# Hand-over of the hidden-tile split from the weight phase to the expert phase inside one shared block

A Trainium2 kernel in raw Bass, reviewed for correctness before it was run.

## The reference

~~~python
import jax
import jax.numpy as jnp
from jax import lax
import numpy as np
D_MODEL = 1024
BATCH = 1
SEQ = 512
DEPTH = 1
GRID_W = 64
CTX_LEN = 256
N_DIR = 2
N_MOD = 6
NORM_EPS = 1e-6
RWKV_HEAD = 64
RWKV_HEADS = 8
D_RWKV = RWKV_HEADS * RWKV_HEAD
LORA_W = 64
LORA_A = 64
LORA_G = 128
RWKV_COLS = 3 * D_RWKV + LORA_W + LORA_A + LORA_G
GN_EPS = 64e-5
MLSTM_HEADS = 4
MLSTM_DQK = 64
MLSTM_DV = 128
D_MLSTM_QK = MLSTM_HEADS * MLSTM_DQK
D_MLSTM = MLSTM_HEADS * MLSTM_DV
MLSTM_CHUNK = 64
IN_SIZES = (RWKV_COLS, 2 * D_MLSTM_QK, D_MLSTM, N_DIR * MLSTM_HEADS, N_DIR * MLSTM_HEADS, D_MLSTM, D_MODEL, D_MODEL)
IN_COLS = RWKV_COLS + 2 * D_MLSTM_QK + 2 * D_MLSTM + 2 * N_DIR * MLSTM_HEADS + 2 * D_MODEL
PEER_HEADS = 8
N_KEYS = 128
N_EXPERTS = N_KEYS * N_KEYS
PEER_TOPK = 16
PEER_QDIM = 256
KEY_DIM = PEER_QDIM // 2
PEER_BLOCK = 128
kernel_name = "hybrid_rwkv7_mlstm_peer_dit_layer"
def split_sizes(z, sizes):
    return jnp.split(z, np.cumsum(sizes)[:-1].tolist(), axis=-1)
def rmsnorm(z, g):
    zf = z.astype(jnp.float32)
    y = zf * lax.rsqrt(jnp.mean(zf * zf, axis=-1, keepdims=True) + NORM_EPS)
    return y.astype(z.dtype) * g
def modulate(h, shift, scale):
    return h * (1.0 + scale) + shift
def centred_conv3(z, w, axis):
    n = z.shape[axis]
    pad = [(0, 0)] * z.ndim
    pad[axis] = (1, 1)
    zp = jnp.pad(z, pad)
    prev = lax.slice_in_dim(zp, 0, n, axis=axis)
    nxt = lax.slice_in_dim(zp, 2, n + 2, axis=axis)
    return w[0] * prev + w[1] * z + w[2] * nxt
def both_dirs(z):
    return jnp.stack([z, jnp.flip(z, axis=1)], axis=2)
def orient(z):
    return jnp.stack([z[:, :, 0], jnp.flip(z[:, :, 1], axis=1)], axis=2)
def rwkv_branch(feats, S0, lp, need_out):
    B, T, _ = feats.shape
    r, k, v, wd, ad, gd = split_sizes(feats.astype(jnp.float32), (D_RWKV, D_RWKV, D_RWKV, LORA_W, LORA_A, LORA_G))
    w_log = -jax.nn.softplus(-(lp["rwkv_w0"] + jnp.einsum("btr,zrc->btzc", jnp.tanh(wd), lp["rwkv_w_up"]))) - 0.5
    decay = jnp.exp(-jnp.exp(w_log))
    a = jax.nn.sigmoid(lp["rwkv_a0"] + jnp.einsum("btr,zrc->btzc", ad, lp["rwkv_a_up"]))
    kk = (k * lp["rwkv_k_k"]).reshape(B, T, RWKV_HEADS, RWKV_HEAD)
    kk = (kk / jnp.maximum(jnp.linalg.norm(kk, axis=-1, keepdims=True), 1e-12)).reshape(B, T, D_RWKV)
    k_eff = k[:, :, None] * (1.0 + (a - 1.0) * lp["rwkv_k_a"])
    def heads(z):
        return jnp.moveaxis(z.reshape(B, T, N_DIR, RWKV_HEADS, RWKV_HEAD), 1, 0)
    xs = (heads(orient(k_eff)), heads(both_dirs(v)), heads(orient(decay)), heads(both_dirs(kk)), heads(orient(a)))
    if need_out:
        xs = xs + (heads(both_dirs(r)),)
    def step(S, inp):
        k_t, v_t, w_t, kk_t, a_t = inp[:5]
        s_kk = jnp.einsum("...vk,...k->...v", S, kk_t)
        S = S * w_t[..., None, :] - s_kk[..., :, None] * (kk_t * a_t)[..., None, :] + v_t[..., :, None] * k_t[..., None, :]
        if need_out:
            return S, jnp.einsum("...vk,...k->...v", S, inp[5])
        return S, None
    S, out = lax.scan(step, S0, xs)
    if not need_out:
        return None, S
    out = orient(jnp.moveaxis(out, 0, 1))
    mu = jnp.mean(out, axis=-1, keepdims=True)
    var = jnp.mean((out - mu) ** 2, axis=-1, keepdims=True)
    ln_w = lp["rwkv_ln_w"].reshape(RWKV_HEADS, RWKV_HEAD)
    ln_b = lp["rwkv_ln_b"].reshape(RWKV_HEADS, RWKV_HEAD)
    gn = (out - mu) * lax.rsqrt(var + GN_EPS) * ln_w + ln_b
    rh = r.reshape(B, T, 1, RWKV_HEADS, RWKV_HEAD)
    kh = k_eff.reshape(B, T, N_DIR, RWKV_HEADS, RWKV_HEAD)
    vh = v.reshape(B, T, 1, RWKV_HEADS, RWKV_HEAD)
    bonus = jnp.sum(rh * kh * lp["rwkv_r_k"].reshape(RWKV_HEADS, RWKV_HEAD), axis=-1, keepdims=True) * vh
    y = jnp.sum(gn + bonus, axis=2).reshape(B, T, D_RWKV)
    g = jax.nn.sigmoid(gd) @ lp["rwkv_g_up"]
    return (y * g).astype(feats.dtype), S
def mlstm_branch(qk, v, i_pre, f_pre, o_pre, state0, lp, need_out):
    B, T, _ = v.shape
    H = MLSTM_HEADS
    nc = T // MLSTM_CHUNK
    q, k = jnp.split(jax.nn.silu(qk.astype(jnp.float32)), 2, axis=-1)
    q = both_dirs(q.reshape(B, T, H, MLSTM_DQK))
    k = both_dirs(k.reshape(B, T, H, MLSTM_DQK) * MLSTM_DQK ** -0.5)
    vv = both_dirs(v.astype(jnp.float32).reshape(B, T, H, MLSTM_DV))
    ig = orient(i_pre.astype(jnp.float32).reshape(B, T, N_DIR, H) + lp["mlstm_i_b"])
    lf = orient(jax.nn.log_sigmoid(f_pre.astype(jnp.float32).reshape(B, T, N_DIR, H) + lp["mlstm_f_b"]))
    def chunks(z):
        z = z.reshape((B, nc, MLSTM_CHUNK) + z.shape[2:])
        return jnp.moveaxis(jnp.moveaxis(z, 1, 0), 2, 4)
    causal = jnp.tril(jnp.ones((MLSTM_CHUNK, MLSTM_CHUNK), dtype=bool))
    def step(carry, inp):
        C, n, m = carry
        kc, vc, ic, fc = inp[:4]
        b = jnp.cumsum(fc, axis=-1)
        b_end = b[..., -1]
        g_end = b_end[..., None] - b + ic
        m_new = jnp.maximum(b_end + m, jnp.max(g_end, axis=-1))
        w_end = jnp.exp(g_end - m_new[..., None])
        keep = jnp.exp(b_end + m - m_new)
        C_new = keep[..., None, None] * C + jnp.einsum("...sv,...sd->...vd", vc * w_end[..., None], kc)
        n_new = keep[..., None] * n + jnp.einsum("...s,...sd->...d", w_end, kc)
        if not need_out:
            return (C_new, n_new, m_new), None
        qc = inp[4]
        log_d = jnp.where(causal, b[..., :, None] - b[..., None, :] + ic[..., None, :], -jnp.inf)
        inter = b + m[..., None]
        m_row = jnp.maximum(inter, jnp.max(log_d, axis=-1))
        s = jnp.einsum("...jd,...sd->...js", qc, kc) * jnp.exp(log_d - m_row[..., None])
        a_inter = jnp.exp(inter - m_row)
        num = jnp.einsum("...js,...sv->...jv", s, vc) + a_inter[..., None] * jnp.einsum("...vd,...jd->...jv", C, qc)
        den = jnp.sum(s, axis=-1) + a_inter * jnp.einsum("...d,...jd->...j", n, qc)
        h = num / jnp.maximum(jnp.abs(den), jnp.exp(-m_row))[..., None]
        return (C_new, n_new, m_new), h
    xs = (chunks(k), chunks(vv), chunks(ig), chunks(lf))
    if need_out:
        xs = xs + (chunks(q),)
    state, h = lax.scan(step, state0, xs)
    if not need_out:
        return None, state
    h = jnp.moveaxis(jnp.moveaxis(h, 4, 2), 0, 1).reshape(B, T, N_DIR, H, MLSTM_DV)
    h = orient(h)
    h = h * lax.rsqrt(jnp.mean(h * h, axis=-1, keepdims=True) + NORM_EPS) * lp["mlstm_norm_g"].reshape(H, MLSTM_DV)
    y = jnp.sum(h, axis=2).reshape(B, T, D_MLSTM) * jax.nn.sigmoid(o_pre.astype(jnp.float32))
    return y.astype(v.dtype), state
def token_mixer(P, rwkv_s0, mlstm_s0, lp, on_grid, need_out):
    B, T, _ = P.shape
    rw, qk, mv, ml_i, ml_f, ml_o, gate_a, gate_b = split_sizes(P, IN_SIZES)
    if on_grid:
        rows = T // GRID_W
        rw = centred_conv3(rw.reshape(B, rows, GRID_W, -1), lp["rwkv_conv"], 2).reshape(B, T, -1)
        def to_col(z):
            return z.reshape(B, rows, GRID_W, -1).transpose(0, 2, 1, 3)
        qk = centred_conv3(to_col(qk), lp["mlstm_conv"], 2).reshape(B, T, -1)
        mv, ml_i, ml_f, ml_o = [to_col(z).reshape(B, T, -1) for z in (mv, ml_i, ml_f, ml_o)]
    else:
        rw = centred_conv3(rw, lp["rwkv_conv"], 1)
        qk = centred_conv3(qk, lp["mlstm_conv"], 1)
    y_a, rwkv_s = rwkv_branch(rw, rwkv_s0, lp, need_out)
    y_b, mlstm_s = mlstm_branch(qk, mv, ml_i, ml_f, ml_o, mlstm_s0, lp, need_out)
    if not need_out:
        return None, rwkv_s, mlstm_s
    if on_grid:
        y_b = y_b.reshape(B, GRID_W, rows, -1).transpose(0, 2, 1, 3).reshape(B, T, -1)
    merged = jax.nn.sigmoid(gate_a) * (y_a @ lp["w_branch_a"]) + jax.nn.sigmoid(gate_b) * (y_b @ lp["w_branch_b"])
    return merged @ lp["w_out"], rwkv_s, mlstm_s
def peer_ffn(h, wq, keys, u, v):
    B, T, D = h.shape
    nb = (B * T) // PEER_BLOCK
    def block(hb):
        q = (hb @ wq).reshape(PEER_BLOCK, PEER_HEADS, 2, KEY_DIM)
        s = jnp.einsum("mhpd,hpkd->mhpk", q, keys).astype(jnp.float32)
        s1, i1 = lax.top_k(s[:, :, 0], PEER_TOPK)
        s2, i2 = lax.top_k(s[:, :, 1], PEER_TOPK)
        cand = (s1[..., :, None] + s2[..., None, :]).reshape(PEER_BLOCK, PEER_HEADS, PEER_TOPK * PEER_TOPK)
        sc, ci = lax.top_k(cand, PEER_TOPK)
        idx = (jnp.take_along_axis(i1, ci // PEER_TOPK, axis=-1) * N_KEYS
               + jnp.take_along_axis(i2, ci % PEER_TOPK, axis=-1)).reshape(PEER_BLOCK, -1)
        g = jax.nn.softmax(sc, axis=-1).reshape(PEER_BLOCK, -1)
        act = jax.nn.gelu(jnp.einsum("med,md->me", u[idx], hb), approximate=False)
        return jnp.einsum("me,med->md", (g * act).astype(hb.dtype), v[idx])
    return lax.map(block, h.reshape(nb, PEER_BLOCK, D)).reshape(B, T, D)
def setup_inputs(seed: int = 0) -> dict:
    key = jax.random.key(seed)
    ks = jax.random.split(key, 32)
    L = DEPTH
    def nrm(k, shape, s):
        return jax.random.normal(k, shape, jnp.float32) * s
    shift_init = jnp.array([0.25, 0.5, 0.25], jnp.float32)[None, :, None]
    return {
        "x": nrm(ks[0], (BATCH, SEQ, D_MODEL), 1.0),
        "c": nrm(ks[1], (BATCH, D_MODEL), 1.0),
        "ctx": nrm(ks[2], (BATCH, CTX_LEN, D_MODEL), 1.0),
        "c_ctx": nrm(ks[3], (D_MODEL,), 1.0),
        "ada_w": nrm(ks[4], (L, D_MODEL, N_MOD * D_MODEL), 0.3 * D_MODEL ** -0.5),
        "ada_b": nrm(ks[5], (L, N_MOD * D_MODEL), 0.02),
        "norm1_g": 1.0 + nrm(ks[6], (L, D_MODEL), 0.1),
        "w_in": nrm(ks[7], (L, D_MODEL, IN_COLS), D_MODEL ** -0.5),
        "rwkv_conv": shift_init + nrm(ks[8], (L, 3, RWKV_COLS), 0.05),
        "rwkv_w0": jax.random.uniform(ks[9], (L, N_DIR, D_RWKV), jnp.float32, minval=-6.0, maxval=1.0),
        "rwkv_w_up": nrm(ks[10], (L, N_DIR, LORA_W, D_RWKV), 0.5 * LORA_W ** -0.5),
        "rwkv_a0": nrm(ks[11], (L, N_DIR, D_RWKV), 0.5),
        "rwkv_a_up": nrm(ks[12], (L, N_DIR, LORA_A, D_RWKV), 0.5 * LORA_A ** -0.5),
        "rwkv_g_up": nrm(ks[13], (L, LORA_G, D_RWKV), LORA_G ** -0.5),
        "rwkv_k_k": 0.85 + nrm(ks[14], (L, D_RWKV), 0.05),
        "rwkv_k_a": 1.0 + nrm(ks[15], (L, D_RWKV), 0.05),
        "rwkv_r_k": nrm(ks[16], (L, D_RWKV), 0.1),
        "rwkv_ln_w": 1.0 + nrm(ks[17], (L, D_RWKV), 0.1),
        "rwkv_ln_b": nrm(ks[18], (L, D_RWKV), 0.01),
        "mlstm_conv": shift_init + nrm(ks[19], (L, 3, 2 * D_MLSTM_QK), 0.05),
        "mlstm_i_b": nrm(ks[20], (L, N_DIR, MLSTM_HEADS), 0.5),
        "mlstm_f_b": 3.0 + nrm(ks[21], (L, N_DIR, MLSTM_HEADS), 0.5),
        "mlstm_norm_g": 1.0 + nrm(ks[22], (L, D_MLSTM), 0.1),
        "w_branch_a": nrm(ks[23], (L, D_RWKV, D_MODEL), D_RWKV ** -0.5),
        "w_branch_b": nrm(ks[24], (L, D_MLSTM, D_MODEL), D_MLSTM ** -0.5),
        "w_out": nrm(ks[25], (L, D_MODEL, D_MODEL), D_MODEL ** -0.5),
        "norm2_g": 1.0 + nrm(ks[26], (L, D_MODEL), 0.1),
        "peer_wq": nrm(ks[27], (L, D_MODEL, PEER_HEADS * PEER_QDIM), D_MODEL ** -0.5),
        "peer_keys": nrm(ks[28], (L, PEER_HEADS, 2, N_KEYS, KEY_DIM), KEY_DIM ** -0.5),
        "peer_u": nrm(ks[29], (L, N_EXPERTS, D_MODEL), D_MODEL ** -0.5),
        "peer_v": nrm(ks[30], (L, N_EXPERTS, D_MODEL), PEER_HEADS ** -0.5),
        "final_g": 1.0 + nrm(ks[31], (D_MODEL,), 0.1),
    }
def reference(x, c, ctx, c_ctx, ada_w, ada_b, norm1_g, w_in, rwkv_conv, rwkv_w0, rwkv_w_up, rwkv_a0,
              rwkv_a_up, rwkv_g_up, rwkv_k_k, rwkv_k_a, rwkv_r_k, rwkv_ln_w, rwkv_ln_b, mlstm_conv,
              mlstm_i_b, mlstm_f_b, mlstm_norm_g, w_branch_a, w_branch_b, w_out, norm2_g, peer_wq,
              peer_keys, peer_u, peer_v, final_g):
    B = x.shape[0]
    silu_c = jax.nn.silu(c)
    silu_cc = jax.nn.silu(c_ctx)
    for i in range(DEPTH):
        last = i == DEPTH - 1
        lp = {
            "rwkv_conv": rwkv_conv[i], "rwkv_w0": rwkv_w0[i], "rwkv_w_up": rwkv_w_up[i],
            "rwkv_a0": rwkv_a0[i], "rwkv_a_up": rwkv_a_up[i], "rwkv_g_up": rwkv_g_up[i],
            "rwkv_k_k": rwkv_k_k[i], "rwkv_k_a": rwkv_k_a[i], "rwkv_r_k": rwkv_r_k[i],
            "rwkv_ln_w": rwkv_ln_w[i], "rwkv_ln_b": rwkv_ln_b[i], "mlstm_conv": mlstm_conv[i],
            "mlstm_i_b": mlstm_i_b[i], "mlstm_f_b": mlstm_f_b[i], "mlstm_norm_g": mlstm_norm_g[i],
            "w_branch_a": w_branch_a[i], "w_branch_b": w_branch_b[i], "w_out": w_out[i],
        }
        sh1, sc1, gt1, sh2, sc2, gt2 = [z[:, None] for z in jnp.split(silu_c @ ada_w[i] + ada_b[i], N_MOD, axis=-1)]
        csh1, csc1, cgt1, csh2, csc2, cgt2 = jnp.split(silu_cc @ ada_w[i] + ada_b[i], N_MOD, axis=-1)
        rwkv0 = jnp.zeros((B, N_DIR, RWKV_HEADS, RWKV_HEAD, RWKV_HEAD), jnp.float32)
        mlstm0 = (jnp.zeros((B, N_DIR, MLSTM_HEADS, MLSTM_DV, MLSTM_DQK), jnp.float32),
                  jnp.zeros((B, N_DIR, MLSTM_HEADS, MLSTM_DQK), jnp.float32),
                  jnp.zeros((B, N_DIR, MLSTM_HEADS), jnp.float32))
        hc = modulate(rmsnorm(ctx, norm1_g[i]), csh1, csc1)
        out_c, rwkv_s, mlstm_s = token_mixer(hc @ w_in[i], rwkv0, mlstm0, lp, False, not last)
        hx = modulate(rmsnorm(x, norm1_g[i]), sh1, sc1)
        out_x, _, _ = token_mixer(hx @ w_in[i], rwkv_s, mlstm_s, lp, True, True)
        x = x + gt1 * out_x
        x = x + gt2 * peer_ffn(modulate(rmsnorm(x, norm2_g[i]), sh2, sc2), peer_wq[i], peer_keys[i], peer_u[i], peer_v[i])
        if not last:
            ctx = ctx + cgt1 * out_c
            ctx = ctx + cgt2 * peer_ffn(modulate(rmsnorm(ctx, norm2_g[i]), csh2, csc2), peer_wq[i], peer_keys[i], peer_u[i], peer_v[i])
    return rmsnorm(x, final_g)
_drawn_inputs = setup_inputs
def setup_inputs(seed=0):
    import zlib
    import numpy as np
    out = dict(_drawn_inputs(seed))
    spreads = {}
    factors = {'c_ctx': 4.706,
     'ada_b': 3.251,
     'rwkv_w_up': 8.0,
     'rwkv_a0': 3.786,
     'rwkv_a_up': 4.893,
     'rwkv_k_k': 8.0,
     'rwkv_k_a': 8.0,
     'rwkv_r_k': 4.343,
     'rwkv_ln_w': 6.656,
     'rwkv_ln_b': 56.789,
     'mlstm_i_b': 64.0,
     'mlstm_f_b': 59.432,
     'mlstm_norm_g': 6.015,
     'norm2_g': 4.462}
    for name, (base, spread) in spreads.items():
        noise = np.random.default_rng([zlib.crc32(name.encode()), seed]).standard_normal(out[name].shape)
        drawn = base * np.exp(spread * noise) if base else spread * noise
        out[name] = jnp.asarray(drawn.astype(out[name].dtype))
    for name, factor in factors.items():
        out[name] = (out[name] * factor).astype(out[name].dtype)
    return out
~~~

## The kernel before

This version failed with a semaphore race:

~~~text
SemaphoreRace: Pool (I-11222) increments semaphore 156:hd_lo from 96 to 97 and is not ordered after SP (I-11920)'s wait for it >= 96, which can be met by DVE (I-9382) (incremented it to 96) and also by this update: on hardware the wait may pass after either.
~~~

Parts that the change does not touch are left out, as marked.

~~~python
from contextlib import ExitStack
import numpy as np
import concourse.bass as bass
from concourse import mybir
F32 = mybir.dt.float32
F32R = mybir.dt.float32r
U32 = mybir.dt.uint32
ALU = mybir.AluOpType
ACT = mybir.ActivationFunctionType
AX = mybir.AxisListType
P = 128
D = 1024
KT = D // P
TX, TC = 512, 256
GRID_W = 64
ROWS = TX // GRID_W
N_MOD = 6
NORM_EPS = 1e-6
NEG = -1e30
D_RWKV = 512
RW_TILES = 14
PAIRS = 4
C = 64
GN_EPS = 64e-5
DECAY = float(np.exp(-0.5))
MH = 4
DQK, DV = 64, 128
MC = 128
GROWS = 36
QK_TILES = 4
PH, NK, TOPK = 8, 128, 16
# ... lines 32 to 53 left out
class Buffers:
    def __init__(self):
        self.used = []
    def semaphore(self, nc, name):
        s = nc.alloc_semaphore(name)
# ... lines 59 to 64 left out
def alloc(nc, ctx, side="left"):
    def sb(name, shape, dt=F32):
        return ctx.enter_context(nc.sbuf_tensor(name, shape, dt, side=side))
    return sb
MOD_W = 512
MOD_TILES = N_MOD * D // MOD_W
MOD_FIRST = 2 * D // MOD_W
PER = MOD_W // P
LAG = 3
LATE = (MOD_TILES - MOD_FIRST) * PER
ORDER = (0, 2, 1)
R_TILE = 3
def phase_front(nc, a, b, h_dram):
    with ExitStack() as ctx:
        sb = alloc(nc, ctx)
        def sem(name):
            return b.semaphore(nc, name)
        def psum(name, shape):
            return ctx.enter_context(nc.psum_tensor(name, shape, F32))
# ... lines 84 to 413 left out
HALF_DECAY = 0.5 * DECAY
LEVELS = [2, 4, 8, 16, 32]
M_NEG1_ST, M_STRICT, M_NEG_INCL, M_INCL, M_OFF = 0, 1, 2, 3, 4
N_MASKS = 4 + len(LEVELS)
# ... lines 418 to 434 left out
def phase_rwkv_features(nc, a, b, f, T, tag):
    nch = T // C
    with ExitStack() as ctx:
        sb = alloc(nc, ctx)
        def sem(name):
            return b.semaphore(nc, name + tag)
# ... lines 441 to 447 left out
        ps = [ctx.enter_context(nc.psum_tensor(f"ps_rf{k}" + tag, [P, 512], F32)) for k in range(4)]
        ps_n = [ctx.enter_context(nc.psum_tensor(f"ps_rn{k}" + tag, [P, 512], F32)) for k in range(PAIRS)]
# ... lines 450 to 561 left out
def phase_rwkv_scan(nc, a, b, f, T, tag, need_out):
    nch = T // C
    with ExitStack() as ctx:
        sb = alloc(nc, ctx)
        def sem(name):
            return b.semaphore(nc, name + tag)
        def each(name, shape):
            return [sb(f"{name}{g}" + tag, shape) for g in range(2)]
        RW = (3 if need_out else 2) * C
        UN = RW - C
# ... lines 572 to 577 left out
        psw = [[ctx.enter_context(nc.psum_tensor(f"ps_rs{g}{k}" + tag, [P, 2, 512], F32)) for k in range(2)]
# ... lines 579 to 862 left out
O_TILES, PART = MH, 3
N_TILES = O_TILES + PART * KT + KT
class MergeWeights:
    def __init__(self, nc, ctx, a, b):
# ... lines 867 to 872 left out
        self.raw_in = [b.semaphore(nc, f"mg_raw{k}") for k in range(2)]
        self.w_hi, self.w_lo, self.w_mm, self.o_tanh = (b.semaphore(nc, f"mg_{n}") for n in ("w_hi_done", "w_lo_done",
# ... lines 875 to 883 left out
def phase_rwkv_output(nc, a, b, h_dram, mg):
    f = b.fX
    with ExitStack() as ctx:
        sb = alloc(nc, ctx)
        def sem(name):
            return b.semaphore(nc, name)
# ... lines 890 to 894 left out
        ps = [ctx.enter_context(nc.psum_tensor(f"ps_ro{k}", [P, TX], F32)) for k in range(8)]
# ... lines 896 to 1010 left out
NEG_M, INTER, FLOOR = 0, 1, 2
COL_C, COL_W, COL_INTER, COL_FLOOR = 0, 1, 2, 3
F_ROW = 64
LN_MAX = 85.0
UNITS = 2 * MH
V_ORDER = [(TX + n * MC) // MC for n in range(TC // MC)] + list(range(TX // MC))
V_LATE = 2
def phase_values(nc, a, b):
    T = TX + TC
    NCH = T // MC
    with ExitStack() as ctx:
        sb = alloc(nc, ctx)
        def sem(name):
            return b.semaphore(nc, name)
# ... lines 1025 to 1036 left out
        ps_x = ctx.enter_context(nc.psum_tensor("ps_gx", [P, TX], F32))
        ps_c = ctx.enter_context(nc.psum_tensor("ps_gc", [P, 512], F32))
        ps_v = [ctx.enter_context(nc.psum_tensor(f"ps_pv{k}", [P, 512], F32)) for k in range(2)]
        ps_t = [ctx.enter_context(nc.psum_tensor(f"ps_gt{k}", [P, 512], F32)) for k in range(2)]
# ... lines 1041 to 1166 left out
def phase_mlstm(nc, a, b):
    n_c, n_x = TC // MC, TX // MC
    HP = MH // 2
# ... lines 1170 to 1173 left out
    W = DV + 1
    FRESH = 2 * W
    with ExitStack() as ctx:
        sb = alloc(nc, ctx)
        def sem(name):
            return b.semaphore(nc, name)
# ... lines 1180 to 1190 left out
        LOW = 64
# ... lines 1192 to 1195 left out
        ps_s = [ctx.enter_context(nc.psum_tensor(f"ps_ms{k}", [P, 512], F32)) for k in range(2)]
        ps_e = [ctx.enter_context(nc.psum_tensor(f"ps_me{k}", [P, 512], F32)) for k in range(2)]
        ps_u = [ctx.enter_context(nc.psum_tensor(f"ps_mu{k}", [P, 512], F32)) for k in range(2)]
        ps_i = [ctx.enter_context(nc.psum_tensor(f"ps_mi{k}", [P, 512], F32)) for k in range(2)]
# ... lines 1200 to 1479 left out
class FirstQuery:
    def __init__(self, nc, ctx, b):
# ... lines 1482 to 1485 left out
        self.keys_in = b.semaphore(nc, "rt_keys")
        self.ring_in = [b.semaphore(nc, f"rt_ring{k}") for k in range(2)]
def phase_merge(nc, a, b, mg, first):
    with ExitStack() as ctx:
        sb = alloc(nc, ctx)
        def sem(name):
            return b.semaphore(nc, name)
# ... lines 1493 to 1500 left out
        ps = [ctx.enter_context(nc.psum_tensor(f"ps_mg{k}", [P, TX], F32)) for k in range(8)]
# ... lines 1502 to 1682 left out
TT = TX // P
LOW = -3.0e38
class Hidden:
    AHEAD = 4
    def __init__(self, nc, ctx, a, b, a_dram):
# ... lines 1688 to 1692 left out
        self.ps = [ctx.enter_context(nc.psum_tensor(f"ps_a{k}", [P, TX], F32)) for k in range(2)]
        self.raw_in = [nc.alloc_semaphore(f"hd_raw_in{k}") for k in range(2)]
        self.stored = [nc.alloc_semaphore(f"hd_stored{k}") for k in range(2)]
        self.w_stored = [nc.alloc_semaphore(f"w_stored{k}") for k in range(2)]
        self.hi, self.lo, self.mm, self.out = (nc.alloc_semaphore(f"hd_{n}") for n in ("hi", "lo", "mm", "out"))
# ... lines 1698 to 1724 left out
ROUTE_T, WEIGHT_T = 7, 16
def phase_route(nc, a, b, hidden, first):
    with ExitStack() as ctx:
        sb = alloc(nc, ctx)
        def sem(name):
            return b.semaphore(nc, name)
# ... lines 1731 to 1733 left out
        S = b.acc[:, 4:8].rearrange("p (h k) (t n) -> p h k t n", h=2, n=NK)
# ... lines 1735 to 1748 left out
        SC = sb("SC", [P, TT, PH, TOPK])
        weight = sb("slot_weight", [P, TT, PH * TOPK])
        total = sb("soft_total", [P, TT * PH])
        ps_q = [ctx.enter_context(nc.psum_tensor(f"ps_q{k}", [P, TX], F32)) for k in range(2)]
        ps_s = [ctx.enter_context(nc.psum_tensor(f"ps_sc{k}", [P, TT, NK], F32)) for k in range(2)]
# ... lines 1754 to 2033 left out
W_TOKENS = 64
W_BLOCKS = TX // W_TOKENS
def phase_weights(nc, a, b, hidden, w_dram, block):
    SUB = 4
    S = 4
    TURNS = 2
    BODY = TURNS * S * SUB
    LOOPS = W_TOKENS // BODY
    with ExitStack() as ctx:
        sb = alloc(nc, ctx)
        def sem(name):
            return b.semaphore(nc, name)
# ... lines 2046 to 2051 left out
        ps = [ctx.enter_context(nc.psum_tensor(f"ps_w{k}", [P, SUB, NK], F32)) for k in range(S)]
        small_in = sem("w_in")
        built, built_a, mm, evac = ([sem(f"w_{n}{k}") for k in range(S)] for n in ("built", "built_act", "mm", "evac"))
        dist = sem("w_dist")
        built_p, fetched, turn = sem("w_built_pool"), sem("w_fetched"), sem("w_turn")
        stored = hidden.w_stored
        n_outer = W_BLOCKS // 2
        steps = TURNS * S // 2
        def bodies(eng, body, after=None):
            with eng.Fori(0, n_outer) as o:
                for half in range(2):
                    with eng.Fori(0, LOOPS) as g:
                        body(o * (2 * BODY * LOOPS) + g * BODY + half * (BODY * LOOPS),
                             o * (2 * LOOPS) + g + half * LOOPS, half, g, o)
                    if after is not None:
                        after(o, half)
        def subs(step):
            return [((2 * step + k) % S, (2 * step + k) // S, (2 * step + k) * SUB) for k in range(2)]
        @block.sync
        def _(sp):
            sp.dma_start(iota, a["iota"]).then_inc(small_in, 16)
            for half in range(2):
                sp.sem_inc(stored[half], 16)
            def body(t0, n, half, g, o):
                for q in range(steps):
                    hidden.store(sp, n + ROUTE_T, q)
                    hidden.next_load(sp, n + ROUTE_T, q)
            def after(o, half):
                for s in range(S):
                    sp.wait_ge(evac[s], o * (2 * LOOPS * TURNS) + ((half + 1) * (LOOPS * TURNS) + 1))
                sp.dma_start(w_dram[o * 2 + half], wb[:, half]).then_inc(stored[half], 16)
            bodies(sp, body, after)
        @block.vector
        def _(v):
            v.wait_ge(small_in, 16)
            def body(t0, n, half, g, o):
                for q in range(steps):
                    for s, r, dt in subs(q):
                        v.wait_ge(mm[s], n * TURNS + (r + 1))
                        for k in range(SUB - 2):
                            v.tensor_scalar(oi[:, s, k], iota, b.slots[:, 0, bass.ds(t0 + (dt + k), 1)],
                                            b.slots[:, 2, bass.ds(t0 + (dt + k), 1)], ALU.is_equal, ALU.mult)
                        v.tensor_tensor(oj[:, s], iota.unsqueeze(1).to_broadcast([P, SUB, NK]),
                                        b.slots[:, 1, bass.ds(t0 + dt, SUB)].unsqueeze(2).to_broadcast([P, SUB, NK]),
                                        ALU.is_equal).then_inc(built[s], 1)
                    hidden.rest(v, n + (ROUTE_T + 1), q)
            bodies(v, body)
        @block.gpsimd
        def _(g_):
            g_.wait_ge(small_in, 16)
            g_.sem_inc(built_p, S)
            def body(t0, n, half, g, o):
                for q in range(steps):
                    for s, r, dt in subs(q):
                        g_.wait_ge(built_p, n * (TURNS * S) + (r * S + s + 1))
                        g_.sem_inc(turn, 1)
                        g_.tensor_copy(cur[:, s], b.slots[:, 0:3:2, bass.ds(t0 + (dt + SUB - 1), 1)].rearrange(
                            "p k o -> p (k o)")).then_inc(fetched, 1)
                        g_.wait_ge(fetched, n * (TURNS * S) + (r * S + s + 1))
                        g_.wait_ge(mm[s], n * TURNS + (r + 1))
                        g_.sem_inc(turn, 1)
                        g_.tensor_scalar(oi[:, s, SUB - 1], iota, cur[:, s, 0:1], cur[:, s, 1:2],
                                         ALU.is_equal, ALU.mult).then_inc(built_p, 1)
            bodies(g_, body)
        @block.tensor
        def _(pe):
            for s in range(S):
                pe.sem_inc(mm[s], 1)
            def body(t0, n, half, g, o):
                for q in range(steps):
                    hidden.multiply(pe, n + ROUTE_T, q)
                    for s, r, dt in subs(q):
                        pe.wait_ge(built[s], n * TURNS + (r + 1))
                        pe.wait_ge(built_a[s], n * TURNS + (r + 1))
                        pe.wait_ge(built_p, n * (TURNS * S) + (r * S + s + S + 1))
                        pe.wait_ge(evac[s], n * TURNS + (r + 1))
                        for k in range(SUB):
                            m = pe.matmul(ps[s][:, k, :], oi[:, s, k], oj[:, s, k], start=True, stop=True)
                        m.then_inc(mm[s], 1)
            bodies(pe, body)
        @block.scalar
        def _(act):
            def measure(t, s):
                act.activation(away[:, s], iota, ACT.Abs, bias=b.slots[:, 3, bass.ds(t, 1)]).then_inc(dist, 1)
            def build(t, s, turn_):
                act.wait_ge(dist, turn_ * S + (s + 1))
                act.activation(oi[:, s, SUB - 2], away[:, s], ACT.Relu, bias=b.slots[:, 2, bass.ds(t, 1)],
                               scale=b.slots[:, 4, bass.ds(t, 1)]).then_inc(built_a[s], 1)
            act.wait_ge(small_in, 16)
            for s in range(S):
                act.sem_inc(evac[s], 1)
                measure(s * SUB + (SUB - 2), s)
                build(s * SUB + (SUB - 2), s, 0)
            def body(t0, n, half, g, o):
                for q in range(steps):
                    hidden.gelu(act, n + ROUTE_T, q)
                    hidden.split(act, n + (ROUTE_T + 1), q)
                    for s, r, dt in subs(q):
                        t_next = t0 + (S * SUB + dt + SUB - 2)
                        measure(t_next, s)
                        act.wait_ge(mm[s], n * TURNS + (r + 2))
                        act.wait_ge(stored[half], o * 16 + 16)
                        act.activation(wb[:, half, :, bass.ds(g * BODY + dt, SUB)].rearrange("p j t -> p t j"),
                                       ps[s][:], ACT.Copy).then_inc(evac[s], 1)
                        build(t_next, s, n * TURNS + (r + 1))
            bodies(act, body)
def phase_experts(nc, a, b, hidden, w_dram, out, block):
    G = 4
    rounds = NK // G
    first_t = ROUTE_T + WEIGHT_T
    with ExitStack() as ctx:
        sb = alloc(nc, ctx)
        def sem(name):
            return b.semaphore(nc, name)
        v_raw = sb("v_raw", [P, G, D])
        vh, vl = sb("v_hi", [P, G, D], F32R), sb("v_lo", [P, G, D], F32R)
        wr = sb("w_ring", [P, 2, W_BLOCKS, 2, W_TOKENS])
        ga = sb("gated", [P, G, TX])
        gh, gl = sb("gated_hi", [P, G, TX], F32R), sb("gated_lo", [P, G, TX], F32R)
        fg = sb("final_g", [P, KT])
        rs = sb("fin_rs", [P, TX])
        sq = v_raw[:].rearrange("p g (h t) -> p (g h) t", t=TX)
        ps_y = [ctx.enter_context(nc.psum_tensor(f"ps_y{k}", [P, TX], F32)) for k in range(KT - 2)] + hidden.ps
        v_in, a_in = ([sem(f"ex_{n}{k}") for k in range(G)] for n in ("v_in", "a_in"))
        w_in = [sem(f"ex_w_in{k}") for k in range(2)]
        v_hi, v_lo, gated, g_hi, g_lo, y_mm = (sem(f"ex_{n}") for n in ("v_hi", "v_lo", "gated", "g_hi", "g_lo", "y_mm"))
        small_in, y_done, x_done, squared, added, summed, rooted, scaled, stored = (
            sem(f"fin_{n}") for n in ("in", "y", "x", "sq", "added", "sum", "root", "scaled", "stored"))
        w_src = w_dram.rearrange("n i j t -> i n j t")
        @block.sync
        def _(sp):
            def load_w(r, p):
                if not isinstance(r, int) or r:
                    sp.wait_ge(gated, r * G + (2 * p - 2))
                sp.dma_start(wr[:, p], w_src[:, :, bass.ds(r * G + 2 * p, 2), :]).then_inc(w_in[p], 16)
            def load_va(r, q):
                if not isinstance(r, int) or r:
                    sp.wait_ge(v_lo, r * G + (q - G + 1))
                sp.dma_start(v_raw[:, q], a["v"][r * G + q]).then_inc(v_in[q], 16)
                if not isinstance(r, int) or r:
                    sp.wait_ge(g_lo, r * G + (q - G + 1))
                else:
                    sp.wait_ge(hidden.stored[q % 2], (q // 2 + 2) * 16)
                sp.dma_start(ga[:, q], hidden.dram[r * G + q]).then_inc(a_in[q], 16)
            sp.dma_start(fg[:], a["final_g"]).then_inc(small_in, 16)
            for half in range(2):
                sp.wait_ge(hidden.w_stored[half], 16 * (W_BLOCKS // 2 + 1))
            for q in range(G):
                if q % 2 == 0:
                    load_w(0, q // 2)
                load_va(0, q)
            with sp.Fori(0, rounds - first_t - 2) as i:
                for q in range(G):
                    hidden.store(sp, i + first_t, q)
                    hidden.next_load(sp, i + first_t, q)
            for q in range(G):
                hidden.store(sp, rounds - 2, q)
                if q < 2:
                    hidden.next_load(sp, rounds - 2, q)
            for q in range(G):
                hidden.store(sp, rounds - 1, q)
            for k in range(2):
                sp.wait_ge(hidden.stored[k], NK // 2 * 16 + 16)
            with sp.Fori(1, rounds) as i:
                for q in range(G):
                    if q % 2 == 0:
                        load_w(i, q // 2)
                    load_va(i, q)
            for j in range(KT):
                sp.wait_ge(scaled, j + 1)
                sp.dma_start(out[:, j, :], b.acc[:, j]).then_inc(stored, 16)
            sp.wait_ge(stored, 16 * KT)
        @block.scalar
        def _(act):
            act.sem_inc(y_mm, G)
            def split_v(r, q):
                act.wait_ge(v_in[q], r * 16 + 16)
                act.wait_ge(y_mm, r * G + (q + 1))
                act.activation(vh[:, q], v_raw[:, q], ACT.Copy).then_inc(v_hi, 1)
            def split_g(r, q):
                act.wait_ge(gated, r * G + (q + 1))
                act.activation(gh[:, q], ga[:, q], ACT.Copy).then_inc(g_hi, 1)
            with act.Fori(0, rounds - first_t - 1) as i:
                for q in range(G):
                    hidden.gelu(act, i + first_t, q)
                    hidden.split(act, i + (first_t + 1), q)
            for q in range(G):
                split_v(0, q)
                split_g(0, q)
                hidden.gelu(act, rounds - 1, q)
            with act.Fori(1, rounds) as i:
                for q in range(G):
                    split_v(i, q)
                    split_g(i, q)
            for j in range(KT):
                act.wait_ge(x_done, j + 1)
                act.activation(sq[:, j], b.x1[:, j], ACT.Square).then_inc(squared, 1)
            act.wait_ge(summed, 1)
            act.activation(rs[:], ps_y[0][:], ACT.Ln, bias=b.eps[:, 0:1], scale=1.0 / D).then_inc(rooted, 1)
            act.wait_ge(rooted, 1)
            act.activation(rs[:], rs[:], ACT.Exp, scale=-0.5).then_inc(rooted, 1)
        @block.gpsimd
        def _(g):
            with g.Fori(0, rounds - first_t - 1) as i:
                for q in range(G):
                    hidden.rest(g, i + (first_t + 1), q)
            for j in range(1, KT - 1):
                g.wait_ge(squared, j + 1)
                if j > 1:
                    g.wait_ge(added, j - 1)
                g.tensor_tensor(sq[:, 0], sq[:, 0], sq[:, j], ALU.add).then_inc(added, 1)
        @block.vector
        def _(v):
            with v.Fori(0, rounds) as i:
                for q in range(G):
                    if q % 2 == 0:
                        v.wait_ge(w_in[q // 2], i * 16 + 16)
                    v.wait_ge(a_in[q], i * 16 + 16)
                    t = ga[:, q].rearrange("p (n t) -> p n t", t=W_TOKENS)
                    v.tensor_tensor(t, t, wr[:, q // 2, :, q % 2, :], ALU.mult).then_inc(gated, 1)
                    v.wait_ge(v_hi, i * G + (q + 1))
                    v.tensor_tensor(vl[:, q], v_raw[:, q], vh[:, q], ALU.subtract).then_inc(v_lo, 1)
                    v.wait_ge(g_hi, i * G + (q + 1))
                    v.tensor_tensor(gl[:, q], ga[:, q], gh[:, q], ALU.subtract).then_inc(g_lo, 1)
            for j in range(KT):
                v.wait_ge(y_done, j + 1)
                v.scalar_tensor_tensor(out=b.x1[:, j], in0=ps_y[j][:], scalar=b.mod[:, 5 * KT + j, 0:1],
                                       in1=b.x1[:, j], op0=ALU.mult, op1=ALU.add).then_inc(x_done, 1)
            v.wait_ge(small_in, 16)
            v.wait_ge(rooted, 2)
            for j in range(KT):
                v.scalar_tensor_tensor(out=b.acc[:, j], in0=b.x1[:, j], scalar=fg[:, j:j + 1], in1=rs[:],
                                       op0=ALU.mult, op1=ALU.mult).then_inc(scaled, 1)
        @block.tensor
        def _(pe):
            with pe.Fori(0, rounds - first_t) as i:
                for q in range(G):
                    hidden.multiply(pe, i + first_t, q)
            def output(m, q, first, last):
                w = slice(m * P, (m + 1) * P)
                return product(pe, ps_y[m][:], vh[:, q, w], vl[:, q, w], gh[:, q], gl[:, q], first, last)
            def ready(r, q):
                pe.wait_ge(v_lo, r * G + (q + 1))
                pe.wait_ge(g_lo, r * G + (q + 1))
            for q in range(G):
                ready(0, q)
                for m in range(KT):
                    if q == 0 and m >= KT - 2:
                        pe.wait_ge(hidden.out, NK + m - (KT - 2) + 1)
                    mm = output(m, q, q == 0, False)
                mm.then_inc(y_mm, 1)
            with pe.Fori(1, rounds - 1) as i:
                for q in range(G):
                    ready(i, q)
                    for m in range(KT):
                        mm = output(m, q, False, False)
                    mm.then_inc(y_mm, 1)
            for q in range(G):
                ready(rounds - 1, q)
            for m in range(KT):
                for q in range(G):
                    mm = output(m, q, False, q == G - 1)
                mm.then_inc(y_done, 1)
            pe.wait_ge(added, KT - 2)
            pe.matmul(ps_y[0][:], b.ones[:], sq[:, 0], start=True, stop=False)
            pe.wait_ge(squared, KT)
            mm = pe.matmul(ps_y[0][:], b.ones[:], sq[:, KT - 1], start=False, stop=True)
            mm.then_inc(summed, 1)
def build_program(nc, a, out):
    with ExitStack() as ctx:
        sb = alloc(nc, ctx)
        b = Buffers()
        b.ones = sb("ones", [P, P])
        b.eps = sb("eps", [P, 4])
        b.ident = sb("ident", [P, P])
        b.mod = sb("mod", [P, N_MOD * KT, 2])
        b.silu_c = sb("silu_c", [P, KT, 2])
        b.acc = sb("mixed", [P, KT, TX])
        b.ya, b.yb = b.acc[:, 0:PAIRS], b.acc[:, PAIRS:]
        mixers = ExitStack()
        b.masks = alloc(nc, mixers)("rwkv_masks", [P, 2, N_MASKS, C])
        b.unit = alloc(nc, mixers)("unit", [P, C])
        b.block_ones = alloc(nc, mixers)("block_ones", [P, P])
        const = ctx.enter_context(nc.semaphore("const_done"))
        with nc.Block() as block:
            @block.gpsimd
            def _(g):
                g.memset(b.ones[:], 1.0).then_inc(const, 1)
                g.memset(b.eps[:, 0:1], NORM_EPS).then_inc(const, 1)
                g.memset(b.eps[:, 1:2], GN_EPS).then_inc(const, 1)
                g.memset(b.eps[:, 2:3], -HALF_DECAY).then_inc(const, 1)
                g.wait_ge(const, 4)
        h_dram = nc.dram_tensor("h_scratch", [P, KT, TX], F32, kind="Internal").ap()
        with mixers:
            sm = alloc(nc, mixers)
            b.fX = sm("fX", [P, RW_TILES, TX])
            spent = ExitStack()
            b.fC = alloc(nc, spent, "right")("fC", [P, RW_TILES, TC])
            b.wa_up = sm("wa_up", [P, 2, D_RWKV])
            b.rw_vecs = sm("rw_vecs", [P, 6, PAIRS])
            b.rwo_vecs = sm("rwo_vecs", [P, 3, PAIRS])
            with ExitStack() as ml:
                sl = alloc(nc, ml)
                b.qX = sl("qX", [P, QK_TILES, TX])
                b.qC = sl("qC", [P, QK_TILES, TC])
                b.vM = sl("vM", [P, (TX + TC) // MC, MH, DV + 1])
                b.ends = sl("gate_ends", [GROWS, (TX + TC) // MC])
                b.neg_m = sl("gate_neg_m", [GROWS, TX])
                b.g_cols = sl("g_cols", [P, 2, (TX + TC) // MC, 2, GROWS])
                with ExitStack() as norm:
                    b.h = alloc(nc, norm)("h_f32", [P, KT, TX + TC])
                    b.w_gates = alloc(nc, norm)("win_gates", [P, KT, F_ROW + GROWS])
                    with ExitStack() as parts:
                        sp_ = alloc(nc, parts)
                        b.hh, b.hl = sp_("h_hi", [P, KT, TX + TC], F32R), sp_("h_lo", [P, KT, TX + TC], F32R)
                        phase_front(nc, a, b, h_dram)
                    later = alloc(nc, ml, "right")
                    b.select = later("select", [GROWS, UNITS, P])
                    b.m_mask = later("m_mask", [P, 2, MC])
                    b.mlstm_g = later("mlstm_g", [P, MH])
                    b.win_v = later("win_v", [P, KT, MH * DV])
                    phase_values(nc, a, b)
                    phase_mlstm(nc, a, b)
            b.clear_semaphores(nc)
            with ExitStack() as rw:
                sr, gone = alloc(nc, rw), alloc(nc, spent, "right")
                b.ke = sr("ke", [P, 2, PAIRS, TX])
                b.kk = gone("kk", [P, PAIRS, TX])
                b.qa = gone("qa", [P, 2, PAIRS, TX])
                b.G = gone("G", [P, 2, PAIRS, TX // C * (C + 1)])
                b.state = gone("rw_state", [P, 2, PAIRS, C])
                phase_rwkv_features(nc, a, b, b.fC, TC, "_c")
                phase_rwkv_scan(nc, a, b, b.fC, TC, "_c", False)
                phase_rwkv_features(nc, a, b, b.fX, TX, "_x")
                b.rwo = sr("rwo", [P, 2, PAIRS, TX])
                phase_rwkv_scan(nc, a, b, b.fX, TX, "_x", True)
                spent.close()
                b.clear_semaphores(nc)
                late = alloc(nc, ctx, "right")
                b.h2h = late("h2_hi", [P, KT, TX], F32R)
                b.h2l = late("h2_lo", [P, KT, TX], F32R)
                merging = ExitStack()
                mg = MergeWeights(nc, merging, a, b)
                phase_rwkv_output(nc, a, b, h_dram, mg)
        w_dram = nc.dram_tensor("w_scratch", [W_BLOCKS, P, NK, W_TOKENS], F32, kind="Internal").ap()
        a_dram = nc.dram_tensor("a_scratch", [NK, P, TX], F32, kind="Internal").ap()
        b.x1 = sb("x1", [P, KT, TX])
        first = FirstQuery(nc, ctx, b)
        with merging:
            phase_merge(nc, a, b, mg, first)
        hidden = Hidden(nc, ctx, a, b, a_dram)
        with ExitStack() as route:
            st = alloc(nc, route)
            b.slots = st("slots", [P, 5, TX + 16])
            phase_route(nc, a, b, hidden, first)
            b.clear_semaphores(nc)
            joined = ExitStack()
            block = joined.enter_context(nc.Block())
            phase_weights(nc, a, b, hidden, w_dram, block)
        with joined:
            phase_experts(nc, a, b, hidden, w_dram, out, block)
def column(v):
    return v.reshape(-1, P).T
def weight_tiles(w):
    k, n = w.shape
    return w.reshape(k // P, P, n // P, P).transpose(2, 1, 0, 3)
def turned(x):
    return x.T.reshape(-1, P, x.shape[0]).transpose(1, 0, 2)
def laid_out(x, c, ctx, c_ctx, ada_w, ada_b, norm1_g, w_in, rwkv_conv, rwkv_w0, rwkv_w_up, rwkv_a0,
             rwkv_a_up, rwkv_g_up, rwkv_k_k, rwkv_k_a, rwkv_r_k, rwkv_ln_w, rwkv_ln_b, mlstm_conv,
             mlstm_i_b, mlstm_f_b, mlstm_norm_g, w_branch_a, w_branch_b, w_out, norm2_g, peer_wq,
             peer_keys, peer_u, peer_v, final_g):
    rw_cols = RW_TILES * P
    ends = np.cumsum([rw_cols, 2 * MH * DQK, MH * DV, 2 * MH, 2 * MH, MH * DV, D, D])
    w_rw, w_qk, w_mv, w_i, w_f, w_o, w_ga, w_gb = np.split(w_in[0], ends[:-1], axis=1)
    gates = np.zeros((D, F_ROW + GROWS), w_in.dtype)
    gate_bias = np.zeros((GROWS, 2), w_in.dtype)
    for k, (w, bias) in enumerate(((w_i, mlstm_i_b[0]), (w_f, mlstm_f_b[0]))):
        for z in range(2):
            gates[:, F_ROW * k + 32 * z:F_ROW * k + 32 * z + MH] = w[:, z * MH:(z + 1) * MH]
            gate_bias[32 * z:32 * z + MH, k] = bias[z]
    w_ab = np.concatenate([w_branch_a[0], w_branch_b[0]], 0)
    merge = np.stack([weight_tiles(w_ga), weight_tiles(w_gb), weight_tiles(w_ab)], 1)
    merge = np.concatenate([weight_tiles(w_o), merge.reshape(3 * KT, P, KT, P), weight_tiles(w_out[0])])
    r = np.arange(P)
    mask = np.zeros((P, 2, MC), np.float32)
    mask[:, 0] = np.where(r[:, None] <= r[None, :], 0.0, NEG)
    mask[:, 1] = np.where(r[:, None] >= r[None, :], 0.0, NEG)
    resets = np.zeros((GROWS, 2, (TX + TC) // MC, MC), np.float32)
    resets[:, 0, :, 1:] = 1.0
    resets[:, 1, :, 0] = NEG
    select = np.zeros((GROWS, UNITS, P), np.float32)
    for u in range(UNITS):
        select[u % MH + 32 * (u // MH), u] = 1.0
    return {
        "xT": turned(x[0]), "ctxT": turned(ctx[0]),
        "cc": np.stack([c[0], c_ctx], -1).reshape(KT, P, 2).transpose(1, 0, 2),
        "ada_w": ada_w[0][:, :R_TILE * MOD_W].reshape(KT, P, R_TILE, MOD_W).transpose(2, 1, 0, 3), "ada_b": column(ada_b[0]),
        "ada_rows": ada_w[0][:, R_TILE * MOD_W:].T.reshape(PER + LATE, P, D), "norm1_g": column(norm1_g[0]),
        "w_rw": weight_tiles(np.concatenate([w_rw, w_qk], 1)),
        "w_mv": w_mv.reshape(KT, P, MH * DV).transpose(1, 0, 2),
        "w_gates": gates.reshape(KT, P, F_ROW + GROWS).transpose(1, 0, 2),
        "rwkv_conv": rwkv_conv[0].reshape(3, RW_TILES, P).transpose(2, 1, 0),
        "mlstm_conv": mlstm_conv[0].reshape(3, QK_TILES, P).transpose(2, 1, 0),
# ... lines 2456 to 2468 left out
        "rwkv_masks": rwkv_masks(), "unit": np.tile(np.eye(C, dtype=np.float32), (2, 1)),
        "block_ones": np.kron(np.eye(2, dtype=np.float32), np.ones((C, C), np.float32)),
        "ident": np.eye(P, dtype=np.float32), "gate_resets": resets, "select": select, "m_mask": mask,
        "iota": np.tile(np.arange(NK, dtype=np.float32), (P, 1)),
    }
def kernel(**inputs):
# ... lines 2475 to 2478 left out
    for name, v in laid_out(**inputs).items():
        v = np.ascontiguousarray(v)
        arrays[f"in_{name}"] = v
        args[name] = nc.dram_tensor(f"in_{name}", v.shape, mybir.dt.from_np(v.dtype), kind="ExternalInput").ap()
    out = nc.dram_tensor("out_y", (P, KT, TX), F32, kind="ExternalOutput").ap()
# ... lines 2484 to 2487 left out
~~~

## The change

The weight phase and the expert phase share one block, so no barrier stands between them. The low half of each expert-input tile is computed by the Vector engine in the weight phase and by Pool in the expert phase, and both count on `hd_lo`. The change makes Pool wait for the Vector engine's last increment before it adds its own. The count then rises in one fixed order and every wait on it has a single meaning.

~~~diff
--- before.py
+++ after.py
@@ -2251,8 +2251,9 @@
             act.wait_ge(rooted, 1)
             act.activation(rs[:], rs[:], ACT.Exp, scale=-0.5).then_inc(rooted, 1)
         @block.gpsimd
         def _(g):
+            g.wait_ge(hidden.lo, (first_t + 1) * G)
             with g.Fori(0, rounds - first_t - 1) as i:
                 for q in range(G):
                     hidden.rest(g, i + (first_t + 1), q)
             for j in range(1, KT - 1):
~~~

## The check

The check is the build for the chip, then a run in the instruction-level simulator with its race detector on. The run must end, and the outputs must be finite and agree with the reference within bounds. The ways it can end:

A. it passes
B. a data race: two accesses to the same memory (SBUF, PSUM or DRAM) that nothing orders, a PSUM bank conflict among them
C. a semaphore race: a wait that different increments can meet, or an increment or clear that is not ordered with a wait and can change what the wait sees
D. deadlock or hang: instructions wait on each other for ever, whether the build finds the cycle, the simulator stops, or the run times out
E. NaN or inf turns up in an output or on the way
F. wrong values: finite, but they differ from the reference by more than the check allows
G. a read of memory that was never written or still holds another tile's data, or an access out of bounds
H. the build refuses the kernel: no space, an operand or instruction that the hardware rules do not allow, or a check of the builder such as low-precision accumulation
I. the chip stops the program with an error

## The review, before the run

**The changed semaphore, `hd_lo`.**
- `first_t` is 7 + 16 = 23, so the new line waits for 24 * 4 = 96.
- In the weight phase LOOPS = 64 // 32 = 2, so there are 4 * 2 * 2 = 16 bodies of 4 steps. The last is `hidden.rest(v, n + (ROUTE_T + 1), q)` with n = 15, q = 3, which is tile 95. The Vector engine therefore leaves the count at exactly 96, as the earlier message says.
- Pool then does rounds 24 to 31, which is 32 increments, and ends at 128.
- Vector increment 96, Pool's wait and Pool's increment 97 now form a chain. A wait for at least 96 by SP or PE can no longer pass without the Vector engine's last write.
- A residual risk is a checker that demands order after SP's wait itself rather than after the increment that met it.

**Deadlock.** The Vector engine's last `rest` needs only Pool's weight-phase work, which precedes the new wait in Pool's stream. PE's last `built_p` wait is 120 + 4 + 3 + 4 + 1 = 132, equal to the initial 4 plus 128. No cycle appears.

**Expert-phase counts.**
- `gelu` covers rounds 23 to 30 plus 31, `multiply` covers 23 to 31, and `store` covers 23 to 29, then 30 and 31.
- `y_mm` starts at 4 and round 1 waits for 5 upward.
- PE enters `hidden.ps` only after `hidden.out` reaches 129 and 130.
- The `w_stored` wait is 16 * 5 = 80 per half, which is the initial 16 plus four stores.
- `added` reaches 6, and `sq` reuses `v_raw` only after `x_done`.

All of these agree.

**SBUF reuse across the joined block (least trust).** `b.slots` and the weight-phase tiles are freed on the left side. `phase_experts` then allocates from the left, with `v_raw` first, so `v_raw` should lie on the bytes of `b.slots`. With no barrier, only semaphores protect the old readers.

SP's first `v_raw` loads follow the `evac[s]` waits and the `w_stored` waits. The last `evac` wait is 24 + 9 = 33, the final increment. On ACT, however, the order is evacuation with `.then_inc(evac[s], 1)` and afterwards `build(t_next, s, n * TURNS + (r + 1))`.

The final look-ahead build (n = 15, s = 3, t_next = 480 + 46 = 526) therefore runs after the last event SP waits on. It increments `built_a[3]` to 33, while PE waits for at most 32. Nothing waits for it.

That build reads `b.slots[:, 2, 526]` and `b.slots[:, 4, 526]`. With rows of 528 floats, these sit at bytes 6328 and 10552 of the partition. `v_raw[:, 1]` covers 4096 to 8191 and `v_raw[:, 2]` covers 8192 to 12287.

For round 0, `load_va` adds only a wait on old `hidden.stored` values (32 or 48), issued after the `v_raw` load. No path leads from that ACT read to these DMA writes. The large `w_dram` store delays the loads in practice, but a delay is not an order.

The earlier run would probably have stopped before this point. Pool's increment to 97 needs one `multiply`, one `gelu` and one split. The `v_raw` loads wait for a 4 MiB store.

A second doubt is `sp.dma_start(fg[:], a["final_g"])`, issued before the `w_stored` waits. `fg` starts 80 KiB into the freed region. If `wb` reaches that far, the load writes bytes that the last store reads. The Trainium skill's DMA page says two DMAs on one queue are not ordered. The allocation lines are not shown, so this stays open.

**Other reuse.**
- `vh`, `vl`, `gh` and `gl` are first written after `v_in` or `a_in`, hence after the stores.
- The PSUM banks of the weight phase are rewritten only after ACT's splits, which follow every evacuation in ACT's order.

**Numerics and build.** The change is a constant wait. The arithmetic of `rest` is unchanged.

The `hd_lo` fault looks cured. The unordered `slots`/`v_raw` pair is the likeliest next stop.

A 0.35, B 0.43, C 0.14, D 0.02, E 0.01, F 0.02, G 0.02, H 0.01, I 0.00

Forecast: B.

## The result

The version failed with a data race.

~~~text
RaceCondition: Single-core race (core 0)
WRITE(v_raw) without proper synchronization with prior op READ(slots) which is Activation instruction #1371, but this WRITE is only synchronized with Activation instructions through #1370. The current op is SDMA packets on HWDGE queue of SP (qSPDynamicHW) engines 0,1,2,3,4,5,6,7,8,9,10,11,12,13,14,15 (#345 on engine 0).
Prior Instruction I-10826 : ACT Activation out=[dt.float32@mixed_set+1792:[[4096, 128], [1, 128]]] in=[dt.float32@w_away_set+384:[[512, 128], [1, 128]], dt.float32@slots_set:R[Activation_tmp_10818][[2640, 128], [1, 1]], dt.float32@slots_set:R[Activation_tmp_10824][[2640, 128], [1, 1]], 0] func=ActivationFunctionType.Relu  update:S[w_built_act3]++1
Current Instruction I-10840 :  SP DMACopy out=[dt.float32@v_raw_set+1024:[[4096, 128], [1, 1024]]] in=[dt.float32@in_v_set+131072:[[1024, 128], [1, 1024]]] queue=qSPDynamicHW mode=Copy oob_is_err=True cce_op=AluOpType.bypass single_packet=False ant_dge_precooked=True  update:S[ex_v_in1]+=16
~~~

## The repair

A later version passed the same check. Against the failing version:

~~~diff
--- before.py
+++ after.py
@@ -2075,18 +2075,20 @@
             def body(t0, n, half, g, o):
                 for q in range(steps):
                     hidden.store(sp, n + ROUTE_T, q)
                     hidden.next_load(sp, n + ROUTE_T, q)
             def after(o, half):
                 for s in range(S):
                     sp.wait_ge(evac[s], o * (2 * LOOPS * TURNS) + ((half + 1) * (LOOPS * TURNS) + 1))
                 sp.dma_start(w_dram[o * 2 + half], wb[:, half]).then_inc(stored[half], 16)
             bodies(sp, body, after)
+            for s in range(S):
+                sp.wait_ge(built_a[s], 2 * n_outer * LOOPS * TURNS + 1)
         @block.vector
         def _(v):
             v.wait_ge(small_in, 16)
             def body(t0, n, half, g, o):
                 for q in range(steps):
                     for s, r, dt in subs(q):
                         v.wait_ge(mm[s], n * TURNS + (r + 1))
                         for k in range(SUB - 2):
                             v.tensor_scalar(oi[:, s, k], iota, b.slots[:, 0, bass.ds(t0 + (dt + k), 1)],
~~~

## Why

**The fault.** `phase_weights` and `phase_experts` share one `nc.Block()`, so only semaphores order the last reads of `b.slots` before the first writes to the memory that `v_raw` takes over. The reads of one instruction were left out.

On ACT, each step evacuates the PSUM bank with `.then_inc(evac[s], 1)`. It then runs the look-ahead `build(t_next, s, n * TURNS + (r + 1))`, which reads `b.slots` rows 2 and 4. SP's last signal from ACT is the `evac[s]` wait in `after`. At o = 3, half = 1 that wait is 24 + 8 + 1 = 33, which equals the 1 + 16 * 2 increments of each `evac[s]`. The wait for `evac[3]` therefore covers ACT up to its last evacuation, and the build comes directly after it.

**Matching the message.**
- The destination `mixed_set+1792` is 3 * 512 + 2 * 128, which is `oi[:, 3, SUB - 2]`. The update is `w_built_act3`. This is a build with s = 3.
- Every earlier s = 3 build precedes the last `evac[3]` increment in ACT's order, so only the last can be unordered: n = 15, q = 3, r = 1. Its `t_next` is 480 + 16 + 28 + 2 = 526. "Through #1370" against "#1371" fits the evacuation and the build behind it.
- The write `v_raw_set+1024`, from `in_v_set+131072`, is `v_raw[:, 1]` loaded from `a["v"][1]`, that is `load_va(0, 1)`.
- If `slots` and `v_raw` start at the same byte, the bias lies at float 2 * 528 + 526 = 1582, inside 1024 to 2047. The scale lies at 4 * 528 + 526 = 2638, inside `v_raw[:, 2]`. The load at q = 0 touches neither, which agrees with the report coming at q = 1.

The `hidden.w_stored` waits before the loads add nothing for ACT, because the stores they count are themselves ordered only behind `evac`. PE does not help either: its last wait on `built_a[3]` is 15 * 2 + 2 = 32, and the final build makes the count 33.

**What the change had to do with it.** The added `g.wait_ge(hidden.lo, (first_t + 1) * G)` touches neither buffer. The unordered pair stands in the earlier text too, and the change did not create it. The `hd_lo` message did not return, and the later version passes with this line kept.

**The repair.** After `bodies(sp, body, after)`, SP waits for `built_a[s]` to reach 2 * 4 * 2 * 2 + 1 = 33. That is the preamble's increment plus 32 from the bodies. It is the full count, so only the final build's own increment can meet it, and the wait stands before every SP instruction of `phase_experts`.

This is a real order and not a silenced check. The wait on `built_a[3]` does the work. The last builds of s = 0, 1 and 2 precede the last `evac[3]` increment on ACT and were covered already. No deadlock arises, because the final build waits only for `dist`, which ACT itself has incremented.

**Not settled.** The start addresses of `slots` and `v_raw` are not printed, and the slot offsets sit in registers. The outputs shown do not say why the earlier run reported the semaphore race first.

## On a chip

Probably only the checker objects: the final build needs nothing beyond ACT's own `dist`, while the `v_raw` loads wait for a 4 MiB store to finish. Even a spoiled read would enter only `oi[:, 3, SUB - 2]`, which no later matmul reads and which belongs to `mixed`, rewritten at the end. This rests on the code; no chip run is shown.

## The review in hindsight

The review was right and named the exact pair. The deciding step was to look at what ACT does after its last signal: "The final look-ahead build (n = 15, s = 3, t_next = 480 + 46 = 526) therefore runs after the last event SP waits on." It closed the other exits by counting that PE waits for at most 32 of 33, and it put one operand in `v_raw[:, 1]`, the write the tool reported.

Its second doubt, the early `fg` load, did not come true in the checker. The repaired version leaves that load ahead of the `w_stored` waits and passes. The remark that the earlier run "would probably have stopped before this point" stays an inference.

One thing was left unsaid: the result of that last build is never used, so the race was a fault of order rather than a threat to the output.

## What to carry to other kernels

When two phases share a block and the second reuses the first one's memory, list for each engine its last access to the old memory, and every DMA that touches it, and find the wait that covers that very instruction. A loop that works ahead can leave extra work on its last trip, after the increment that others wait for. A wait on an earlier instruction of the same engine does not cover it, however long the delay; wait for the final count of the semaphore that the last reader itself increments.
